# GpSimd output sums of the full attention: their place in the query-block loop and after it

A Trainium2 kernel in raw Bass, reviewed for correctness before it was run.

## The reference

~~~python
import math
import jax, jax.numpy as jnp
from jax import lax
import numpy as np
D_MODEL = 1024
BATCH = 1
SEQ = 1024
DEPTH = 1
ML_H = 4
ML_HD = D_MODEL // 8
ML_W = ML_H * ML_HD
ML_CONV = 4
ML_CHUNK = 64
ATT_H = 8
ATT_KV = 2
ATT_HD = 64
ATT_W = ATT_H * ATT_HD
WINDOW = 128
ATT_BLOCK = WINDOW
ROPE_THETA = 10000.0
MIX_W = ML_W + ATT_W
IN_COLS = 4 * ML_W + 2 * ML_H + ATT_W + 2 * ATT_KV * ATT_HD
D_FF = 2816
FFN_CONV = 3
N_MOD = 6
RMS_EPS = 1e-6
def rms_norm(x, g):
    xf = x.astype(jnp.float32)
    y = xf * lax.rsqrt(jnp.mean(xf * xf, axis=-1, keepdims=True) + RMS_EPS)
    return (y * g.astype(jnp.float32)).astype(x.dtype)
def causal_dwconv(x, w, b):
    k_len, ch = w.shape
    y = lax.conv_general_dilated(
        x, w[:, None, :].astype(x.dtype), window_strides=(1,),
        padding=((k_len - 1, 0),), dimension_numbers=("NWC", "WIO", "NWC"),
        feature_group_count=ch)
    return y + b.astype(x.dtype)
def rope(x, pos):
    half = x.shape[-1] // 2
    inv = ROPE_THETA ** (-jnp.arange(half, dtype=jnp.float32) / half)
    ang = pos.astype(jnp.float32)[:, None] * inv[None, :]
    cos = jnp.cos(ang)[None, :, None, :]
    sin = jnp.sin(ang)[None, :, None, :]
    xf = x.astype(jnp.float32)
    x1, x2 = xf[..., :half], xf[..., half:]
    return jnp.concatenate([x1 * cos - x2 * sin, x2 * cos + x1 * sin], axis=-1)
def sliding_window_attention(q, k, v, sinks):
    B, S, H, D = q.shape
    G = k.shape[2]
    R = H // G
    nb = S // ATT_BLOCK
    qb = q.reshape(B, nb, ATT_BLOCK, G, R, D)
    kb = k.reshape(B, nb, ATT_BLOCK, G, D)
    vb = v.reshape(B, nb, ATT_BLOCK, G, D)
    pad = ((0, 0), (1, 0), (0, 0), (0, 0), (0, 0))
    kband = jnp.concatenate([jnp.pad(kb, pad)[:, :-1], kb], axis=2)
    vband = jnp.concatenate([jnp.pad(vb, pad)[:, :-1], vb], axis=2)
    s = jnp.einsum('bnqgrd,bnkgd->bngrqk', qb, kband) * (1.0 / math.sqrt(D))
    qi = jnp.arange(ATT_BLOCK)[:, None] + ATT_BLOCK
    kj = jnp.arange(2 * ATT_BLOCK)[None, :]
    rel = qi - kj
    band = (rel >= 0) & (rel < WINDOW)
    kpos = jnp.arange(nb)[:, None, None] * ATT_BLOCK + kj[None] - ATT_BLOCK
    valid = band[None] & (kpos >= 0)
    s = jnp.where(valid[None, :, None, None], s, -jnp.inf)
    sk = sinks.astype(jnp.float32).reshape(G, R)[None, None, :, :, None, None]
    m = jnp.maximum(jnp.max(s, axis=-1, keepdims=True), sk)
    p = jnp.exp(s - m)
    denom = jnp.sum(p, axis=-1, keepdims=True) + jnp.exp(sk - m)
    p = p / denom
    o = jnp.einsum('bngrqk,bnkgd->bnqgrd', p, vband)
    return o.reshape(B, S, H, D)
def mlstm_chunkwise(q, k, v, i_pre, logf):
    B, S, H, D = q.shape
    L = ML_CHUNK
    nc = S // L
    to_c = lambda t: t.reshape(B, nc, L, H, D).transpose(1, 0, 3, 2, 4)
    to_cg = lambda t: t.reshape(B, nc, L, H).transpose(1, 0, 3, 2)
    causal = jnp.tril(jnp.ones((L, L), dtype=bool))
    def step(carry, xs):
        C, n, m = carry
        qc, kc, vc, ic, fc = xs
        b = jnp.cumsum(fc, axis=-1)
        dmat = jnp.where(causal, b[..., :, None] - b[..., None, :] + ic[..., None, :], -jnp.inf)
        m_inter = b + m[..., None]
        m_t = jnp.maximum(m_inter, jnp.max(dmat, axis=-1))
        w_inter = jnp.exp(m_inter - m_t)
        sqk = jnp.einsum('bhtd,bhsd->bhts', qc, kc) * jnp.exp(dmat - m_t[..., None])
        num = jnp.einsum('bhts,bhsd->bhtd', sqk, vc) + \
            w_inter[..., None] * jnp.einsum('bhvk,bhtk->bhtv', C, qc)
        den = jnp.sum(sqk, axis=-1) + w_inter * jnp.einsum('bhk,bhtk->bht', n, qc)
        h = num / jnp.maximum(jnp.abs(den), jnp.exp(-m_t))[..., None]
        b_last = b[..., -1]
        g = b_last[..., None] - b + ic
        m_new = jnp.maximum(b_last + m, jnp.max(g, axis=-1))
        decay = jnp.exp(b_last + m - m_new)
        ws = jnp.exp(g - m_new[..., None])
        C_new = decay[..., None, None] * C + jnp.einsum('bhsv,bhsk->bhvk', vc * ws[..., None], kc)
        n_new = decay[..., None] * n + jnp.einsum('bhs,bhsk->bhk', ws, kc)
        return (C_new, n_new, m_new), h
    init = (jnp.zeros((B, H, D, D), jnp.float32), jnp.zeros((B, H, D), jnp.float32),
            jnp.zeros((B, H), jnp.float32))
    _, hs = lax.scan(step, init, (to_c(q), to_c(k), to_c(v), to_cg(i_pre), to_cg(logf)))
    return hs.transpose(1, 0, 3, 2, 4).reshape(B, S, H, D)
def token_mixer(h, w_in, ml_conv_w, ml_conv_b, ml_i_b, ml_f_b, ml_norm_g,
                attn_sinks, attn_norm_g, w_out):
    B, S, _ = h.shape
    proj = h @ w_in
    cuts = [2 * ML_W, 3 * ML_W, 4 * ML_W, 4 * ML_W + 2 * ML_H, 4 * ML_W + 2 * ML_H + ATT_W]
    qk_ml, v_ml, o_ml, gates, q_at, kv_at = jnp.split(proj, cuts, axis=-1)
    qk_ml = jax.nn.silu(causal_dwconv(qk_ml, ml_conv_w, ml_conv_b)).astype(jnp.float32)
    q_ml = qk_ml[..., :ML_W].reshape(B, S, ML_H, ML_HD)
    k_ml = qk_ml[..., ML_W:].reshape(B, S, ML_H, ML_HD) * (1.0 / math.sqrt(ML_HD))
    v_ml = v_ml.astype(jnp.float32).reshape(B, S, ML_H, ML_HD)
    gates = gates.astype(jnp.float32)
    i_pre = gates[..., :ML_H] + ml_i_b.astype(jnp.float32)
    logf = jax.nn.log_sigmoid(gates[..., ML_H:] + ml_f_b.astype(jnp.float32))
    h_ml = mlstm_chunkwise(q_ml, k_ml, v_ml, i_pre, logf)
    h_ml = rms_norm(h_ml, ml_norm_g)
    h_ml = h_ml * jax.nn.sigmoid(o_ml.astype(jnp.float32).reshape(B, S, ML_H, ML_HD))
    h_ml = h_ml.reshape(B, S, ML_W).astype(h.dtype)
    pos = jnp.arange(S)
    q_at = rope(q_at.reshape(B, S, ATT_H, ATT_HD), pos)
    k_at = rope(kv_at[..., :ATT_KV * ATT_HD].reshape(B, S, ATT_KV, ATT_HD), pos)
    v_at = kv_at[..., ATT_KV * ATT_HD:].astype(jnp.float32).reshape(B, S, ATT_KV, ATT_HD)
    o_at = sliding_window_attention(q_at, k_at, v_at, attn_sinks).reshape(B, S, ATT_W)
    o_at = rms_norm(o_at, attn_norm_g).astype(h.dtype)
    return jnp.concatenate([h_ml, o_at], axis=-1) @ w_out
def conv_ffn(h, w_up, conv_w, conv_b, w_down):
    u = causal_dwconv(h @ w_up, conv_w, conv_b)
    g, val = u[..., :D_FF], u[..., D_FF:]
    return (jax.nn.gelu(g, approximate=True) * val) @ w_down
def first_inputs(seed: int = 0) -> dict:
    key = jax.random.key(seed)
    ks = jax.random.split(key, 24)
    f32 = jnp.float32
    nrm = lambda k, shp, s: jax.random.normal(k, shp, f32) * s
    gain = lambda k, shp: 1.0 + 0.05 * jax.random.normal(k, shp, f32)
    L = DEPTH
    f_bias = jnp.linspace(3.0, 6.0, ML_H, dtype=f32)[None, :] + nrm(ks[7], (L, ML_H), 0.1)
    return {
        "x": nrm(ks[0], (BATCH, SEQ, D_MODEL), 1.0),
        "c": nrm(ks[1], (BATCH, D_MODEL), 1.0),
        "w_ada": nrm(ks[2], (L, D_MODEL, N_MOD * D_MODEL), 0.5 * D_MODEL ** -0.5),
        "b_ada": nrm(ks[3], (L, N_MOD * D_MODEL), 0.02),
        "pre_mix_g": gain(ks[4], (L, D_MODEL)),
        "w_in": nrm(ks[5], (L, D_MODEL, IN_COLS), D_MODEL ** -0.5),
        "ml_conv_w": nrm(ks[6], (L, ML_CONV, 2 * ML_W), ML_CONV ** -0.5),
        "ml_conv_b": nrm(ks[8], (L, 2 * ML_W), 0.02),
        "ml_i_b": nrm(ks[9], (L, ML_H), 0.1),
        "ml_f_b": f_bias,
        "ml_norm_g": gain(ks[10], (L, ML_H, ML_HD)),
        "attn_sinks": nrm(ks[11], (L, ATT_H), 1.0),
        "attn_norm_g": gain(ks[12], (L, ATT_W)),
        "w_out": nrm(ks[13], (L, MIX_W, D_MODEL), MIX_W ** -0.5),
        "post_mix_g": gain(ks[14], (L, D_MODEL)),
        "pre_ffn_g": gain(ks[15], (L, D_MODEL)),
        "w_up": nrm(ks[16], (L, D_MODEL, 2 * D_FF), D_MODEL ** -0.5),
        "ffn_conv_w": nrm(ks[17], (L, FFN_CONV, 2 * D_FF), FFN_CONV ** -0.5),
        "ffn_conv_b": nrm(ks[18], (L, 2 * D_FF), 0.02),
        "w_down": nrm(ks[19], (L, D_FF, D_MODEL), D_FF ** -0.5),
        "post_ffn_g": gain(ks[20], (L, D_MODEL)),
    }
def first_block(x, c, w_ada, b_ada, pre_mix_g, w_in, ml_conv_w, ml_conv_b, ml_i_b,
              ml_f_b, ml_norm_g, attn_sinks, attn_norm_g, w_out, post_mix_g,
              pre_ffn_g, w_up, ffn_conv_w, ffn_conv_b, w_down, post_ffn_g):
    c_act = jax.nn.silu(c)
    for l in range(DEPTH):
        mod = c_act @ w_ada[l] + b_ada[l]
        sh1, sc1, g1, sh2, sc2, g2 = [t[:, None, :] for t in jnp.split(mod, N_MOD, axis=-1)]
        h = rms_norm(x, pre_mix_g[l]) * (1.0 + sc1) + sh1
        y = token_mixer(h, w_in[l], ml_conv_w[l], ml_conv_b[l], ml_i_b[l], ml_f_b[l],
                        ml_norm_g[l], attn_sinks[l], attn_norm_g[l], w_out[l])
        x = x + g1 * rms_norm(y, post_mix_g[l])
        h = rms_norm(x, pre_ffn_g[l]) * (1.0 + sc2) + sh2
        y = conv_ffn(h, w_up[l], ffn_conv_w[l], ffn_conv_b[l], w_down[l])
        x = x + g2 * rms_norm(y, post_ffn_g[l])
    return x
HEAD_DIM = 64
N_Q_HEADS = 8
N_KV_HEADS = 2
Q_PER_KV = N_Q_HEADS // N_KV_HEADS
ATTN_WIDTH = N_Q_HEADS * HEAD_DIM
KV_WIDTH = N_KV_HEADS * HEAD_DIM
ROPE_PAIRS = HEAD_DIM // 4
Q_BLOCK = 128
POOL_WINDOWS = (2, 4, 8, 16)
N_POOL_GROUPS = len(POOL_WINDOWS)
POOL_WIDTH = D_MODEL - ATTN_WIDTH
POOL_GROUP_DIM = POOL_WIDTH // N_POOL_GROUPS
MIX_WIDTH = ATTN_WIDTH + POOL_WIDTH
IN_WIDTH = ATTN_WIDTH + 2 * KV_WIDTH + POOL_WIDTH
D_FF_2 = ((8 * D_MODEL // 3 + 255) // 256) * 256
GRID_W = 64
EPS = 1e-6
def rmsnorm(x, g):
    xf = x.astype(jnp.float32)
    y = xf * lax.rsqrt(jnp.mean(xf * xf, axis=-1, keepdims=True) + EPS)
    return (y * g.astype(jnp.float32)).astype(x.dtype)
def rope_1d(x, ang):
    xf = x.astype(jnp.float32)
    x1, x2 = jnp.split(xf, 2, axis=-1)
    c = jnp.cos(ang)[None, :, None, :]
    s = jnp.sin(ang)[None, :, None, :]
    return jnp.concatenate([x1 * c - x2 * s, x2 * c + x1 * s], axis=-1).astype(x.dtype)
def axial_rope(x, ang_row, ang_col):
    xr, xc = jnp.split(x, 2, axis=-1)
    return jnp.concatenate([rope_1d(xr, ang_row), rope_1d(xc, ang_col)], axis=-1)
def attention_mixer(q, k, v, q_g, k_g, ang_row, ang_col):
    B, S, _ = q.shape
    q = q.reshape(B, S, N_Q_HEADS, HEAD_DIM)
    k = k.reshape(B, S, N_KV_HEADS, HEAD_DIM)
    v = v.reshape(B, S, N_KV_HEADS, HEAD_DIM)
    q = axial_rope(rmsnorm(q, q_g), ang_row, ang_col)
    k = axial_rope(rmsnorm(k, k_g), ang_row, ang_col)
    n_blk = S // Q_BLOCK
    qb = q.reshape(B, n_blk, Q_BLOCK, N_KV_HEADS, Q_PER_KV, HEAD_DIM).transpose(1, 0, 2, 3, 4, 5)
    scale = HEAD_DIM ** -0.5
    def block(qblk):
        s = jnp.einsum('bqkgd,bskd->bkgqs', qblk, k).astype(jnp.float32) * scale
        p = jax.nn.softmax(s, axis=-1)
        return jnp.einsum('bkgqs,bskd->bqkgd', p.astype(v.dtype), v)
    o = lax.map(block, qb)
    return o.transpose(1, 0, 2, 3, 4, 5).reshape(B, S, ATTN_WIDTH)
def pool_mixer(u, pool_w, pool_b, pool_scale):
    B, S, _ = u.shape
    ug = u.reshape(B, S, N_POOL_GROUPS, POOL_GROUP_DIM)
    uf = ug.astype(jnp.float32)
    csum = jnp.concatenate([jnp.zeros_like(uf[:, :1]), jnp.cumsum(uf, axis=1)], axis=1)
    t = jnp.arange(S)
    pooled = []
    for g, w in enumerate(POOL_WINDOWS):
        lo = jnp.clip(t - w // 2, 0, S)
        hi = jnp.clip(t - w // 2 + w, 0, S)
        cnt = (hi - lo).astype(jnp.float32)[None, :, None]
        cg = csum[:, :, g, :]
        mean = (cg[:, hi] - cg[:, lo]) / cnt
        pooled.append(mean - uf[:, :, g, :])
    pooled = jnp.stack(pooled, axis=1).astype(u.dtype)
    y = jnp.einsum('bgsc,gcd->bsgd', pooled, pool_w) + pool_b[None, None]
    return y.reshape(B, S, POOL_WIDTH) * pool_scale
def second_inputs(seed: int = 0) -> dict:
    key = jax.random.key(seed)
    ks = jax.random.split(key, 14)
    f32 = jnp.float32
    def nrm(k, shape, fan_in):
        return jax.random.normal(k, shape, f32) * fan_in ** -0.5
    def gain(k, shape):
        return 1.0 + 0.05 * jax.random.normal(k, shape, f32)
    res_scale = (2 * DEPTH) ** -0.5
    return {
        "x": jax.random.normal(ks[0], (BATCH, SEQ, D_MODEL), f32),
        "norm1_g": gain(ks[1], (DEPTH, D_MODEL)),
        "w_in": nrm(ks[2], (DEPTH, D_MODEL, IN_WIDTH), D_MODEL),
        "q_norm_g": gain(ks[3], (DEPTH, HEAD_DIM)),
        "k_norm_g": gain(ks[4], (DEPTH, HEAD_DIM)),
        "pool_w": nrm(ks[5], (DEPTH, N_POOL_GROUPS, POOL_GROUP_DIM, POOL_GROUP_DIM), POOL_GROUP_DIM),
        "pool_b": 0.02 * jax.random.normal(ks[6], (DEPTH, N_POOL_GROUPS, POOL_GROUP_DIM), f32),
        "pool_scale": gain(ks[7], (DEPTH, POOL_WIDTH)),
        "w_out": nrm(ks[8], (DEPTH, MIX_WIDTH, D_MODEL), MIX_WIDTH) * res_scale,
        "norm2_g": gain(ks[9], (DEPTH, D_MODEL)),
        "w_gate": nrm(ks[10], (DEPTH, D_MODEL, D_FF_2), D_MODEL),
        "w_up": nrm(ks[11], (DEPTH, D_MODEL, D_FF_2), D_MODEL),
        "w_down": nrm(ks[12], (DEPTH, D_FF_2, D_MODEL), D_FF_2) * res_scale,
    }
def second_block(x, norm1_g, w_in, q_norm_g, k_norm_g, pool_w, pool_b, pool_scale,
              w_out, norm2_g, w_gate, w_up, w_down):
    B, S, _ = x.shape
    rows = S // GRID_W
    row = jnp.repeat(jnp.arange(rows), GRID_W).astype(jnp.float32)
    col = (jnp.arange(S) % GRID_W).astype(jnp.float32)
    inv_freq = ROPE_THETA ** (-jnp.arange(ROPE_PAIRS, dtype=jnp.float32) / ROPE_PAIRS)
    ang_row = row[:, None] * inv_freq[None, :]
    ang_col = col[:, None] * inv_freq[None, :]
    splits = [ATTN_WIDTH, ATTN_WIDTH + KV_WIDTH, ATTN_WIDTH + 2 * KV_WIDTH]
    for l in range(DEPTH):
        h = rmsnorm(x, norm1_g[l])
        proj = h @ w_in[l]
        q, k, v, u = jnp.split(proj, splits, axis=-1)
        a = attention_mixer(q, k, v, q_norm_g[l], k_norm_g[l], ang_row, ang_col)
        p = pool_mixer(u, pool_w[l], pool_b[l], pool_scale[l])
        x = x + jnp.concatenate([a, p], axis=-1) @ w_out[l]
        h = rmsnorm(x, norm2_g[l])
        x = x + (jax.nn.silu(h @ w_gate[l]) * (h @ w_up[l])) @ w_down[l]
    return x
def setup_inputs(seed=0):
    out = dict(first_inputs(seed))
    for name, value in second_inputs(seed + 1).items():
        if name != "x":
            out[name + "_2"] = value
    return out
def reference(
    x, c, w_ada, b_ada, pre_mix_g, w_in, ml_conv_w, ml_conv_b, ml_i_b, ml_f_b, ml_norm_g,
    attn_sinks, attn_norm_g, w_out, post_mix_g, pre_ffn_g, w_up, ffn_conv_w, ffn_conv_b, w_down,
    post_ffn_g, norm1_g_2, w_in_2, q_norm_g_2, k_norm_g_2, pool_w_2, pool_b_2, pool_scale_2,
    w_out_2, norm2_g_2, w_gate_2, w_up_2, w_down_2,
):
    x = first_block(
        x, c, w_ada, b_ada, pre_mix_g, w_in, ml_conv_w, ml_conv_b, ml_i_b, ml_f_b, ml_norm_g,
        attn_sinks, attn_norm_g, w_out, post_mix_g, pre_ffn_g, w_up, ffn_conv_w, ffn_conv_b,
        w_down, post_ffn_g,
    )
    return second_block(
        x, norm1_g_2, w_in_2, q_norm_g_2, k_norm_g_2, pool_w_2, pool_b_2, pool_scale_2, w_out_2,
        norm2_g_2, w_gate_2, w_up_2, w_down_2,
    )
_drawn_inputs = setup_inputs
def setup_inputs(seed=0):
    import zlib
    import numpy as np
    out = dict(_drawn_inputs(seed))
    spreads = {}
    factors = {'pre_mix_g': 3.751,
     'ml_conv_b': 8.0,
     'ml_i_b': 200.0,
     'ml_norm_g': 7.46,
     'attn_sinks': 8.0,
     'attn_norm_g': 4.042,
     'post_mix_g': 3.787,
     'pre_ffn_g': 2.773,
     'ffn_conv_b': 6.994,
     'post_ffn_g': 3.962,
     'norm1_g_2': 2.774,
     'q_norm_g_2': 8.0,
     'k_norm_g_2': 8.0,
     'pool_b_2': 6.442,
     'pool_scale_2': 3.127,
     'norm2_g_2': 7.709}
    for name, (base, spread) in spreads.items():
        noise = np.random.default_rng([zlib.crc32(name.encode()), seed]).standard_normal(out[name].shape)
        drawn = base * np.exp(spread * noise) if base else spread * noise
        out[name] = __import__('jax').numpy.asarray(drawn.astype(out[name].dtype))
    for name, factor in factors.items():
        out[name] = (out[name] * factor).astype(out[name].dtype)
    return out
~~~

## The kernel before

This version passed the check below.

Parts that the change does not touch are left out, as marked.

~~~python
import math
from contextlib import ExitStack
import concourse.bass as bass
from concourse import mybir
F32 = mybir.dt.float32
F32R = mybir.dt.float32r
ALU = mybir.AluOpType
ACT = mybir.ActivationFunctionType
AX = mybir.AxisListType
P = 128
D = 1024
T = 1024
DK = D // P
NB = T // P
HALF = 512
FF = 2816
FT = FF // P
ML_H = 4
ML_W = ML_H * P
GATE_COL = 4 * ML_W
EPS = 1e-6
NEG = -1e30
SC = 0.125
RING = 4
RAW = 2
AHEAD = 2
T_IN = 0
N_IN = 22
T_OUT = T_IN + N_IN
T_FF = T_OUT + DK
# ... lines 31 to 34 left out
N_TILES = T_FF2 + 4
PAR_ROWS = [
# ... lines 37 to 42 left out
PAR = {}
# ... lines 44 to 47 left out
class At:
# ... lines 49 to 52 left out
    def val(self, mul=1, add=0):
        return self.off * mul + add if self.i is None else self.i * (self.per * mul) + (self.off * mul + add)
    def half(self, mul=1, add=0):
        return At(self.off // 2, self.i, self.per // 2).val(mul, add)
# ... lines 57 to 79 left out
def block_kernel(nc, a, out):
    ctx = ExitStack()
    with ctx:
        def sb(name, shape, dt=F32):
            return ctx.enter_context(nc.sbuf_tensor(name, shape, dt))
        sems, cleared = {}, []
        def sem(name):
            if name not in sems:
                sems[name] = cleared.pop() if cleared else ctx.enter_context(nc.semaphore(name))
# ... lines 89 to 108 left out
        with nc.sbuf_tensor("selF", [P, ML_H, P], F32) as select_rows, nc.sbuf_tensor("bandR", [P, 2, 2 * P], F32R) as bandR, \
             nc.sbuf_tensor("gateR", [P, 2, DK, 64], F32R) as gateR, nc.sbuf_tensor("gateF", [P, DK, 64], F32) as gateF:
# ... lines 111 to 114 left out
        with nc.sbuf_tensor("row_hi", [P, RING * D], F32) as row_hi:
            pass
        whi = sb("whi", [P, RING, D], F32R)
        with nc.sbuf_tensor("row_lo", [P, RING * D], F32) as row_lo:
            pass
        wlo = sb("wlo", [P, RING, D], F32R)
        with nc.sbuf_tensor("chunk_work", [P, DK * T], F32) as chunk_work:
            pass
        hhi = sb("hhi", [P, DK, T], F32R)
        with nc.sbuf_tensor("lead_work", [P, DK * T], F32) as lead_work:
# ... lines 125 to 127 left out
        FREE_KB = 71
        ATT_KB = 6
        with nc.sbuf_tensor("arena_lead", [P, (FREE_KB - 32 - ATT_KB) * 256], F32), \
             nc.sbuf_tensor("query_operand", [P, ATT_KB * 256], F32R) as att_r, \
             nc.sbuf_tensor("hid_hi", [P, 4, T], F32R) as hidhi, \
             nc.sbuf_tensor("hid_lo", [P, 4, T], F32R) as hidlo:
            pass
        with nc.sbuf_tensor("sum_hi", [P, DK, T], F32R) as sum_hi, nc.sbuf_tensor("sum_lo", [P, DK, T], F32R) as sum_lo:
# ... lines 136 to 145 left out
        ps = [ctx.enter_context(nc.psum_tensor(f"ps{i}", [P, T], F32)) for i in range(4)]
        up, down = ps[0:2], ps[2:4]
        quad = [up[0], up[1], down[0], down[1]]
        x_park = nc.dram_tensor("x_park", (P, DK, T), F32, kind="Internal").ap()
        spill = nc.dram_tensor("spill", (P, 6, T), F32, kind="Internal").ap()
        q_parts = nc.dram_tensor("query_parts", (P, NB, 4, 2, P), F32, kind="Internal").ap()
# ... lines 152 to 304 left out
        ADA_FIRST = 2
# ... lines 306 to 318 left out
        LN_EXP = "natural_log_exp_and_others"
        def coef_col(c, k):
            return coef[:, 8 * c + k:8 * c + k + 1]
        class Norm:
            def __init__(self, name, src, gain, shift, y=None, y_gain=None, x_in=None, x_back=None, given=None, park=True):
# ... lines 324 to 327 left out
                self.x_sum, self.log_done, self.rstd_done = sem(name + "_added"), sem(name + "_logs"), sem(name + "_rstd")
                self.parked, self.scaled = sem(name + "_x_parked"), sem(name + "_scaled")
                self.op_hi, self.op_lo = sem(name + "_hi"), sem(name + "_lo")
                self.rounds = 2 if y is not None else 1
                self.sums = [given] if y is None else [given, up[0][:, :]]
                self.rstd = [cbuf[:, 2, :], cbuf[:, 3, :]]
            def sp(self, sp):
                if self.park:
                    if self.y is not None:
                        sp.wait_ge(self.x_sum, DK)
                    sp.dma_start(x_park, self.src).then_inc(self.parked, 16)
# ... lines 339 to 342 left out
            def act(self, act):
# ... lines 344 to 353 left out
                for k in range(DK):
                    act.wait_ge(self.scaled, last * DK + k + 1)
                    if self.shift is None:
                        ins = nc.scalar.activation(hhi[:, k, :], cbuf[:, k % 2, :], ACT.Copy)
                    else:
# ... lines 359 to 369 left out
            def dve(self, dve):
                src, y, last = self.src, self.y, self.rounds - 1
                if y is not None:
                    dve.wait_ge(self.rstd_done, 1)
                    for k in range(DK + 1):
                        if k < DK:
                            nc.vector.scalar_tensor_tensor(out=y[:, k, :], in0=y[:, k, :], scalar=self.y_gain(k),
                                                           in1=self.rstd[0], op0=ALU.mult, op1=ALU.mult)\
                              .then_inc(self.scaled, 1)
                        if k == 1:
                            dve.wait_ge(self.x_back, 16)
                        if k >= 1:
                            dve.wait_ge(self.scaled, k)
                            nc.vector.tensor_tensor(src[:, k - 1, :], self.x_in[:, k - 1, :], y[:, k - 1, :],
                                                    ALU.add).then_inc(self.x_sum, 1)
                dve.wait_ge(self.rstd_done, last + 1)
                for k in range(DK + 1):
                    if k < DK:
                        if k >= 2:
                            dve.wait_ge(self.op_lo, k - 1)
                        nc.vector.scalar_tensor_tensor(out=cbuf[:, k % 2, :], in0=src[:, k, :], scalar=self.gain(k),
                                                       in1=self.rstd[last], op0=ALU.mult, op1=ALU.mult)\
                          .then_inc(self.scaled, 1)
                    if k >= 1:
                        j = k - 1
                        dve.wait_ge(self.op_hi, j + 1)
                        if self.shift is None:
                            ins = nc.vector.tensor_tensor(hlo[:, j, :], cbuf[:, j % 2, :],
                                                          hhi[:, j, :].bitcast(F32), ALU.subtract)
# ... lines 399 to 406 left out
        with nc.Block("setup") as block:
            @block.gpsimd
            def _(pool):
                ch = Chain(pool, s_pool, pool_n)
                for m in (par_in, identF, onesF, pairF, rotA, rotB, causal, selF, band):
                    ch.step(nc.gpsimd.memset(m[tuple([slice(None)] * len(m.shape))], 1.0 if m is onesF else 0.0))
                ch.step(nc.gpsimd.memset(eps, EPS))
                ch.wait()
# ... lines 415 to 558 left out
        class HalfNorm:
            def __init__(self, name, src, gain, shift, full, y=None, y_gain=None, x_in=None, x_back=None,
                         scaled_y=None, keep=None, back_parts=1):
                self.scaled_y, self.keep, self.back_parts = scaled_y, keep, back_parts
                self.shifted = sem(name + "_shifted") if keep is not None and shift is not None else None
                self.src, self.gain, self.shift, self.full = src, gain, shift, full
                self.y, self.y_gain, self.x_in, self.x_back = y, y_gain, x_in, x_back
                self.rounds = 2 if y is not None else 1
                self.squared = [sem(f"{name}_squares{r}") for r in range(self.rounds)]
                self.added = [sem(f"{name}_squares_added{r}") for r in range(self.rounds)]
                self.summed = [sem(f"{name}_sums{r}") for r in range(self.rounds)]
                self.rstd_done = [sem(f"{name}_rstd{r}") for r in range(self.rounds)]
                self.log_done, self.logs = sem(name + "_logs"), 0
                self.scaled, self.op_hi, self.op_lo = (sem(name + x) for x in ("_scaled", "_hi", "_lo"))
                self.parked = sem(name + "_x_parked")
                if self.rounds == 2:
                    self.y_scaled, self.x_sum = (sem(name + x) for x in ("_y_scaled", "_added"))
            def operand(self, k, tok):
                return cbuf[:, k % 2, tok] if self.keep is None else self.keep[:, k, tok]
            def sums(self, r, h):
                return up[r][:, half(h)]
# ... lines 580 to 651 left out
            def dve_operands(self, dve, h, ks):
                tok, n0 = half(h), h * DK
                for k in ks:
                    if k == 0:
                        dve.wait_ge(self.rstd_done[-1], h + 1)
                    if k < DK:
                        if k >= 2 and self.keep is None:
                            dve.wait_ge(self.op_lo, n0 + k - 1)
                        nc.vector.scalar_tensor_tensor(out=self.operand(k, tok), in0=self.src[:, k, tok], scalar=self.gain(k),
                                                       in1=self.rstd(self.rounds - 1, h), op0=ALU.mult,
                                                       op1=ALU.mult).then_inc(self.scaled, 1)
                    if k >= 1:
                        j = k - 1
                        dve.wait_ge(self.op_hi, n0 + j + 1)
                        if self.shift is None or self.shifted:
                            ins = nc.vector.tensor_tensor(hlo[:, j, tok], self.operand(j, tok),
                                                          hhi[:, j, tok].bitcast(F32), ALU.subtract)
# ... lines 669 to 673 left out
            def act_operands(self, act, h, ks):
                tok = half(h)
                for k in ks:
                    act.wait_ge(self.scaled, h * DK + k + 1)
                    if self.shifted:
                        nc.scalar.activation(self.operand(k, tok), self.operand(k, tok), ACT.Identity, bias=self.shift(k))\
                          .then_inc(self.shifted, 1)
                        act.wait_ge(self.shifted, h * DK + k + 1)
                    if self.shift is None or self.shifted:
                        ins = nc.scalar.activation(hhi[:, k, tok], self.operand(k, tok), ACT.Copy)
                    else:
# ... lines 685 to 727 left out
        LATE = len(late_row)
# ... lines 729 to 732 left out
        LATE_FROM = 8
# ... lines 734 to 739 left out
        rows_dram = nc.dram_tensor("gate_rows", (ML_H, T), F32, kind="Internal").ap()
        gains_dram = nc.dram_tensor("gain_rows", (ML_H, T), F32, kind="Internal").ap()
        gains_stored = sem("gain_rows_stored")
        KEY_SCALE = math.log(float(P) ** -0.5)
# ... lines 744 to 756 left out
        ROPED = (0, 2, 3, 4, 5)
# ... lines 758 to 767 left out
        EXP_FROM = 18
# ... lines 769 to 1037 left out
        VA = P + 1
        work_at = [0]
        def work(*shape):
# ... lines 1041 to 1043 left out
            return v.rearrange("p (a b) -> p a b", b=shape[1]) if len(shape) == 2 else v
        weights_, key_tok, scaled = ([work(ML_H, P) for _ in range(2)] for _ in range(3))
        gate_tok = [work(ML_H, P) for _ in range(3)]
        value_tok, value_w, state = ([work(ML_H, VA) for _ in range(2)] for _ in range(3))
# ... lines 1048 to 1051 left out
        THREE = 3 * VA
# ... lines 1053 to 1069 left out
        c_turned, c_tokens, c_weights, c_values, c_gain = (
            sem("chunk_" + x) for x in ("turned", "tokens", "weights", "values", "gains"))
        c_main, c_update, c_out = (sem("chunk_" + x) for x in ("outputs", "update", "out_turned"))
        c_state, c_zero, c_last, c_den, c_sq, c_log, c_rstd, c_scaled, c_done, c_gained = (
            sem("chunk_" + x) for x in ("state", "ones", "last_head", "den", "squares", "logs", "rstd", "scaled",
                                        "done", "gained"))
        def chunk_sp(sp, first_query):
# ... lines 1077 to 1164 left out
        def chunk_pe(pe, keys):
# ... lines 1166 to 1176 left out
            def update(c):
# ... lines 1178 to 1185 left out
                mm.then_inc(c_update, 1)
            def outputs(c):
                pe.wait_ge(c_weights, c + 1)
                pe.wait_ge(c_tokens, c + 1)
# ... lines 1190 to 1203 left out
            def turn_back(c):
# ... lines 1205 to 1207 left out
                for h in range(ML_H):
                    mm = nc.tensor.transpose(ps_t[:, h, :], scaled[c % 2][:, h, :], identF[:, :])
                mm.then_inc(c_out, 1)
            pe.wait_ge(conv, 8)
# ... lines 1212 to 1217 left out
            for c in range(NB):
                outputs(c)
                if c >= 2:
                    turn_back(c - 2)
# ... lines 1222 to 1229 left out
        def chunk_dve(dve, keys):
# ... lines 1231 to 1264 left out
            def scale(c):
# ... lines 1266 to 1270 left out
                dve.wait_ge(c_scaled_by, c + 1)
                nc.vector.tensor_tensor(scaled[c % 2][:, 0:3, :], ps_main[c % 2][:, :, 0:P],
                                        v[:, 0:3].unsqueeze(2).to_broadcast([P, 3, P]), ALU.mult)
                nc.vector.tensor_scalar(scaled[c % 2][:, 3, :], last_head[c % 2][:, 0:P], v[:, 3:4], None, ALU.mult)\
                  .then_inc(c_scaled, 1)
            def gated(c):
# ... lines 1277 to 1305 left out
        def attention(name, full, stage, ka, va, mix=None, following=None):
# ... lines 1307 to 1330 left out
            st = sb(name + "_stats", [P, 2, 24])
            units = 4 if full else 1
            per_n = 2 * units
            names = ["keys", "klo", "zeros", "vturned", "vhi", "vlo", "scores", "neg_max", "exp", "recip", "scaled",
                     "turned", "p_hi", "p_lo", "pv", "out"]
            names += ["out_copy"] if full else ["stat", "sum", "band", "sinks", "sink_arg"]
            S = {x: sem(f"{name}_{x}") for x in names}
# ... lines 1338 to 1392 left out
            def mixing(n, at):
                return not full and n.i is None and n.off == at
            def norm(n, e):
                return (n, e) if e < per_n else (n + 1, e - per_n)
            def unit(n, e):
                return At(n.off * per_n + e, n.i, n.per * per_n)
            def group(n, e):
                return At(n.off * 2 + e // units, n.i, n.per * 2)
            def ge(eng, s, at, add=0):
                if at.off + add > 0:
                    eng.wait_ge(s, at.val(add=add))
            def tokens(n):
                return bass.ds(n.val(P), P)
            def closes(e):
                return e % units == units - 1
            def half_of(pt, e, h):
                if full:
                    return pt.rearrange("p k (r q) -> p k r q", q=P)[:, 4 * h:4 * h + 4, e % 4, :]
                return pt[:, h, :]
            def half_src(h):
                v = ps_t[:, h * HALF:(h + 1) * HALF]
                return v.rearrange("p (k q) -> p k q", q=P) if full else v
            def gr_before(n, e):
                if e > 0:
                    return group(n, e - 1) if closes(e - 1) else None
                return None if n.off == 0 and n.i is None else group(n, 0) + (-1)
            def group_under(n, e):
                if not full:
                    return gr_before(n, e)
                if e < units and n.off == 0 and n.i is None:
                    return None
                return group(n, e) + (-1)
            def gr_closed(n, e):
                if not full:
                    return gr_before(n, e)
                return group_under(n, e) if closes(e) else None
            def side(gr):
                return (gr.off % 2) if full else 0
            parts = 4 if full else 1
            first_block = At(0)
            with nc.Block(name) as block:
                def gpsimd_program(pool):
                    def band(n):
                        ge(pool, S["pv"], At(2 * n.off, n.i, 2 * n.per), -2)
                        nc.gpsimd.tensor_copy(vband[n.off % 2],
                                              lflat[:, bass.ds(n.val(256, o), 512)]).then_inc(S["band"], 1)
                    def outputs(n, gr, g):
                        pool.wait_ge(S["out_copy"], gr.val(add=1))
                        for half in range(2):
                            o_, t_ = (v[0:64, :].rearrange("p (j s t) -> p j s t", s=2, t=P)[:, :, half, :] for v in (osum, otmp))
                            ins = nc.gpsimd.tensor_tensor(qa[64 * half:64 * half + 64, 2 * g:2 * g + 2, tokens(n)],
                                                          o_, t_, ALU.add)
                        ins.then_inc(S["out"], 1)
                        pool.wait_ge(S["out"], gr.val(add=1))
                    def ahead():
                        lead.pool(pool)
                        if not full:
                            pool.wait_ge(S["vlo"], 1)
                            band(At(0))
                            mix.pool_high(pool, 0)
                    def body(n, more):
                        for e in range(per_n):
                            u, sl = unit(n, e), e % 2
                            pool.wait_ge(S["recip"], u.val(add=1))
                            q = 1 if full else 4
                            p = prob[sl].rearrange("p (r k) -> p r k", k=T // q)
                            nc.gpsimd.tensor_tensor(p, p, st[:, sl, 16:16 + q].unsqueeze(2).to_broadcast([P, q, T // q]),
                                                    ALU.mult).then_inc(S["scaled"], 1)
                            if mixing(n, 0):
                                mix.pool_high(pool, 1 + e)
                            if mixing(n, 5) and e == 0:
                                pool.wait_ge(S["out"], NB)
                            if mixing(n, 5) or mixing(n, 6):
                                mix.pool_square(pool, 2 * (n.off - 5) + e)
                            if mixing(n, 6) and e == 0:
                                mix.pool_add(pool, 0)
                            if mixing(n, 7) and e == 0:
                                mix.pool_add(pool, 1)
                            gr = gr_closed(n, e)
                            if gr is not None and full:
                                outputs(n if e >= units else n + (-1), gr, 1 - e // units)
                        if not full and more:
                            band(n + 1)
                        if not full and not more:
                            clear(pool, used_up)
                    query_blocks(pool, ahead, body)
                    if full:
                        outputs(At(NB - 1), group(At(NB - 1), per_n - 1), 1)
                        lead.pool_last(pool)
                        following.pool(pool)
                if full:
                    block.gpsimd(gpsimd_program)
                q_in = [[sem(f"{name}_queries{j}_{b}") for b in range(2)] for j in range(parts)]
                @block.sync
                def _(sp):
                    def fetch(n):
                        q = qsts[n.off % 2].rearrange("p j s t -> p (j s t)").bitcast(F32)
                        w = 1024 // parts
                        src = q_parts[:, bass.ds(n.val(), 1), :, :, :].rearrange("p n j s t -> p (n j s t)")
                        ge(sp, S["scores"], unit(n, 0), -per_n)
                        if n.off == 1:
                            sp.wait_ge(S["scores"], 1)
                        for j in range(parts):
                            if full and n.off == 0 and n.i is None:
                                lead.sp_query(sp, j)
                            sp.dma_start(q[:, j * w:(j + 1) * w], src[:, j * w:(j + 1) * w]).then_inc(q_in[j][n.off % 2], 16)
                    def body(n, more):
                        if more:
                            fetch(n + 1)
                    if full:
                        lead.sp(sp)
                        query_blocks(sp, lambda: fetch(first_block), body)
                        following.sp(sp)
                    else:
                        lead.sp(sp, lambda: fetch(first_block))
                        query_blocks(sp, lambda: None, body)
                @block.scalar
                def _(act):
                    def exponentials(n, e):
                        n, e = norm(n, e)
                        u, sl = unit(n, e), e % 2
                        act.wait_ge(S["neg_max"], u.val(add=1))
                        ge(act, S["turned"], At(2 * u.off, u.i, 2 * u.per), -2)
                        if full:
                            nc.scalar.activation(prob[sl], up[sl][:, :], ACT.Exp, bias=st[:, sl, 4:5],
                                                 accum_out=st[:, sl, 8:9]).then_inc(S["exp"], 1)
                        else:
                            for r in range(4):
                                nc.scalar.activation(prob[sl][:, r * wk:(r + 1) * wk], up[sl][:, r * wk:(r + 1) * wk],
                                                     ACT.Exp, scale=SC, bias=st[:, sl, 4 + r:5 + r],
                                                     accum_out=st[:, sl, 8 + r:9 + r])
                            act.wait_ge(S["sink_arg"], u.val(add=1))
                            nc.scalar.activation(st[:, sl, 12:16], st[:, sl, 12:16], ACT.Exp).then_inc(S["exp"], 1)
                    def ahead():
                        lead.act(act)
                        exponentials(At(0), 0)
                    def body(n, more):
                        for e in range(per_n):
                            if full and n.off == 0 and n.i is None:
                                lead.act_unit(act, e)
                            if e + 1 < per_n or more:
                                exponentials(n, e + 1)
                            u, gr = unit(n, e), group(n, e)
                            if mixing(n, 7) and e == 1:
                                mix.act_first_root(act)
                            if e % units == 0:
                                ge(act, S["pv"], gr, -1)
                            for h in range(2):
                                act.wait_ge(S["turned"], u.val(2, h + 1))
                                nc.scalar.activation(half_of(pths[(e // units) % 2], e, h), half_src(h),
                                                     ACT.Copy).then_inc(S["p_hi"], 1)
                            gr = gr_closed(n, e)
                            if gr is not None and full:
                                copy_out(gr)
                            elif gr is not None:
                                take_out(n if e else n + (-1), gr, ((e - 1) // units) % 2)
                        if not more and full:
                            mix.act_early(act)
                            copy_out(group(n, per_n - 1))
                        elif not more:
                            take_out(n, group(n, per_n - 1), 1)
                    def take_out(n, gr, g):
                        act.wait_ge(S["pv"], gr.val(add=1))
                        for half in range(2):
                            o_ = ps_o[side(gr)][0:64, :].rearrange("p (j s t) -> p j s t", s=2, t=P)[:, :, half, :]
                            ins = nc.scalar.activation(qa[64 * half:64 * half + 64, 2 * g:2 * g + 2, tokens(n)], o_,
                                                       ACT.Copy)
                        ins.then_inc(S["out"], 1)
                    def copy_out(gr):
                        act.wait_ge(S["pv"], gr.val(add=1))
                        ge(act, S["out"], gr)
                        nc.scalar.activation(otmp[0:64, :], ps_o[side(gr)][64:128, :], ACT.Copy)
                        nc.scalar.activation(osum[0:64, :], ps_o[side(gr)][0:64, :], ACT.Copy).then_inc(S["out_copy"], 1)
                    query_blocks(act, ahead, body)
                    if full:
# ... lines 1568 to 1571 left out
                def _(pe):
                    def scores(n, e, first=False):
# ... lines 1574 to 1586 left out
                        else:
                            mask = 0 if n.off == 0 and n.i is None else 1
                            keys = bass.ds(n.val(P), 2 * P)
                            for pr in range(2):
# ... lines 1591 to 1601 left out
                    def turn(n, e):
                        u, sl = unit(n, e), e % 2
                        pe.wait_ge(S["scaled"], u.val(add=1))
                        for h in range(2):
                            ge(pe, S["p_lo"], At(2 * u.off + h, u.i, 2 * u.per), -1)
# ... lines 1607 to 1611 left out
                            mm.then_inc(S["turned"], 1)
                    def values(gr, g, last, keys=range(nkc)):
                        if keys[0] == 0:
                            pe.wait_ge(S["p_lo"], last.val(2, 2))
                            ge(pe, S["out"], gr, -1 if full else 0)
                        if not full:
                            pe.wait_ge(S["band"], gr.half(1, 1))
                        o_ = ps_o[side(gr)]
                        for k in keys:
                            if full:
# ... lines 1622 to 1626 left out
                            else:
                                v = vband[(gr.off // 2) % 2][:, (2 * k + g) * P:(2 * k + g + 1) * P]
                                v_lo, v_hi = v[:, 0:64], v[:, 64:128]
                                nc.tensor.matmul(o_[0:64, :], v_hi, pths[g][:, k, :], start=(k == 0), stop=False)
# ... lines 1631 to 1647 left out
                    def body(n, more):
                        for e in range(per_n):
                            if full and n.off == 0 and n.i is None:
                                if e == 2:
                                    pe.wait_ge(S["klo"], 2)
                                if e == units:
                                    pe.wait_ge(pooling.biased, 3)
                            if e + 2 < per_n or more:
                                scores(n, e + 2)
                            if mixing(n, 7) and e == 1:
# ... lines 1658 to 1661 left out
                            turn(n, e)
                            if full and n.off == 0 and n.i is None:
                                lead.pe_unit(pe, e)
                            if group_under(n, e) is not None:
                                if full:
                                    part = e % units
                                    values(group_under(n, e), 1 - e // units, unit(n, e) + (-1),
                                           range(2 * part, 2 * part + 2))
                                else:
                                    values(gr_before(n, e), ((e - 1) // units) % 2, unit(n, e) + (-1))
                        if not more and not full:
                            mix.pe_tile(pe, 1)
                        if not more:
                            values(group(n, per_n - 1), 1, unit(n, per_n - 1))
                    query_blocks(pe, ahead, body)
                    if full:
                        following.pe(pe)
                @block.vector
                def _(dve):
# ... lines 1681 to 1707 left out
                    def split_probs(n, e):
                        u = unit(n, e)
                        i = (e // units) % 2
                        for h in range(2):
                            dve.wait_ge(S["p_hi"], u.val(2, h + 1))
# ... lines 1713 to 1729 left out
                    def body(n, more):
                        for e in range(per_n):
                            if full and n.off == 0 and n.i is None:
                                lead.dve_unit(dve, e)
                            if e + 1 < per_n or more:
                                reciprocals(*norm(n, e + 1))
                            if e + 2 < per_n or more:
                                maxima(n, e + 2)
                            split_probs(n, e)
# ... lines 1739 to 1781 left out
        class Mix:
# ... lines 1783 to 1796 left out
            def pool_high(self, pool, j):
                nc.gpsimd.tensor_copy(hhi[:, j, :], self.tile(j)).then_inc(self.op_hi, 1)
# ... lines 1799 to 1847 left out
            def act(self, act):
# ... lines 1849 to 1851 left out
                nc.scalar.activation(hhi[:, 3, :], self.tile(3), ACT.Copy).then_inc(self.op_hi, 1)
# ... lines 1853 to 1861 left out
            def low(self, dve, j):
                dve.wait_ge(self.op_hi, j + 1)
                nc.vector.tensor_tensor(hlo[:, j, :], self.tile(j), hhi[:, j, :].bitcast(F32), ALU.subtract)\
# ... lines 1865 to 1993 left out
        class SplitFeedForward:
            PAIRS = FT
            Q = FT // 2
            SUM_AT = {1: 2, 2: 3, 4: 1, 6: 4}
            T_AT = {1: (0, 0), 3: (0, 1), 2: (4, 1), 4: (4, 0)}
            T_OF = {1: 2, 2: 3, 4: 1, 5: 4}
            T_SPLITS = [(i, k) for k in range(4) for i in (1, 3, 2)] + [(4, k) for k in range(4)]
            DOWN = (("11", None, None, 0), ("12", None, None, 1), ("22", None, None, 6), ("sum", None, None, 4),
                    ("21", "11", ALU.subtract, 5), ("21", "22", ALU.add, 3), ("12", "sum", ALU.subtract, 2))
            UNITS = 7 * Q
            SUMS_FROM = 4 * Q
            X_PARTS = ((0, 1), (4, 1), (4, 0), (0, 0))
            X_UNITS = (12, 14, 16, 18) + tuple(range(3 * Q + 1, 3 * Q + 9)) + (45, 47, 49, 51)
            BEHIND = (3, 7, 7, 7, 7, 4)
            IN_LAST = {3: (0, 1), 4: (2, 3), 5: (4,), 6: (5, 6)}
            COL1 = 1
            FIRST = tuple(range(7))
            def __init__(self, name, base, y, lead, norm, gate_w, val_w, v0, down_w, finish):
# ... lines 2012 to 2017 left out
                self.hid_blocks = nc.dram_tensor(name + "_blocks", (7, self.Q, P, HALF), F32, kind="Internal").ap()
                self.down_sums = nc.dram_tensor(name + "_sums", (self.Q, P, HALF), F32, kind="Internal").ap()
# ... lines 2020 to 2099 left out
            def store_hidden(self, sp, q):
                F = self.F
# ... lines 2102 to 2109 left out
            def store_hidden_sums(self, sp, q):
                F = self.F
# ... lines 2112 to 2140 left out
            def sp(self, sp):
                F = self.F
# ... lines 2143 to 2261 left out
            def pe(self, pe):
                F = self.F
# ... lines 2264 to 2298 left out
            def act_gate(self, act, p):
                act.wait_ge(self.norm.scaled, 2 * DK)
                multiplied(act, At(self.base + 2 * p))
                nc.scalar.activation(self.gate_of(p), quad[2 * p][:, :], ACT.Silu).then_inc(self.F["gate"], 1)
            def act_second_gate(self, act, j):
                F = self.F
# ... lines 2305 to 2420 left out
            def dve_ended(self, dve, i):
                F = self.F
# ... lines 2423 to 2516 left out
            def pool_operands(self, pool, k):
                F = self.F
# ... lines 2519 to 2542 left out
            def pool(self, pool):
                F = self.F
# ... lines 2545 to 2567 left out
        band_park = nc.dram_tensor("band_park", (P, 2, 2 * P), F32, kind="Internal").ap()
        class ConvFeedForward(SplitFeedForward):
            COL1 = 0
            FIRST = (0, 3, 6, 1, 2, 4, 5)
            TAIL = ("x_in", "tap0", "step0", "conv0", "tap", "step", "conv", "gelu", "prod", "band")
# ... lines 2573 to 2613 left out
            def sp(self, sp):
                F = self.F
# ... lines 2616 to 2675 left out
            def act_taps(self, act, p):
                act.wait_ge(self.norm.scaled, 2 * DK)
                for t in range(2):
                    multiplied(act, At(self.base + 2 * p + t))
# ... lines 2680 to 2947 left out
            def dve_ended(self, dve, i):
                F = self.F
# ... lines 2950 to 3011 left out
        PADT = T + 16
# ... lines 3013 to 3018 left out
        class Pooling:
# ... lines 3020 to 3035 left out
            def sums(self, pool, g, n):
# ... lines 3037 to 3041 left out
                for lv in range(g + 1):
                    d = 1 << lv
                    span -= d
                    self.link(pool, nc.gpsimd.tensor_tensor(nxt[:, 0:span], cur[:, 0:span], cur[:, d:d + span], ALU.add))
                    cur, nxt = nxt, (two if nxt is one else one)
                return cur[:, 8 - (1 << g):8 - (1 << g) + T], nxt[:, 0:T - 16]
            def ends(self, pool, g, s):
# ... lines 3049 to 3286 left out
        class Operands:
# ... lines 3288 to 3292 left out
            def hi(self, act, j):
# ... lines 3294 to 3297 left out
                nc.scalar.activation(hhi[:, j, :], self.tile(j), ACT.Copy).then_inc(self.op_hi, 1)
            def low(self, dve, j):
                dve.wait_ge(self.op_hi, self.order.index(j) + 1)
                nc.vector.tensor_tensor(hlo[:, j, :], self.tile(j), hhi[:, j, :].bitcast(F32), ALU.subtract)\
# ... lines 3302 to 3423 left out
        retired = retire("attn_")
        for x in ("keys", "klo", "zeros", "vturned", "vhi", "vlo", "scores", "neg_max", "exp", "recip", "scaled",
                  "turned", "p_hi", "p_lo", "pv", "out", "out_copy", "queries0_0", "queries0_1", "queries1_0", "queries1_1", "queries2_0", "queries2_1", "queries3_0", "queries3_1"):
            sem("attn2_" + x)
# ... lines 3428 to 3435 left out
        class Output:
            EARLY, LATE = range(NB // 2, NB), range(NB // 2)
# ... lines 3438 to 3505 left out
_INS = ["x", "c", "w_ada", "b_ada", "pre_mix_g", "w_in", "ml_conv_w", "ml_conv_b", "ml_i_b", "ml_f_b", "ml_norm_g",
# ... lines 3507 to 3509 left out
def position_tables():
# ... lines 3511 to 3515 left out
    one = _np.tile(ang1, (4, 1))
# ... lines 3517 to 3519 left out
    two = _np.tile(_np.concatenate([row, row, col, col]), (2, 1))
# ... lines 3521 to 3526 left out
def kernel(**inputs):
# ... lines 3528 to 3534 left out
    for name, v in given.items():
        arrays[f"in_{name}"] = v
        args[name] = nc.dram_tensor(f"in_{name}", v.shape, mybir.dt.from_np(v.dtype), kind="ExternalInput").ap()
    out = nc.dram_tensor("out", (1, T, D), F32, kind="ExternalOutput").ap()
# ... lines 3539 to 3542 left out
~~~

## The change

In the full attention, GpSimd multiplies each unit's probabilities by the reciprocals, and also adds the two halves of each finished output group into `qa`. Until now the add came at the unit where ScalarE had only just copied the group out, so GpSimd stalled there and delayed the next unit's scaling. The change moves each add two units later, to the second unit of the following half block, behind a wait on that unit's own scaling. The first block then emits no output, and the last block's two groups are added after the loop.

~~~diff
--- before.py
+++ after.py
@@ -1467,18 +1467,20 @@
                             if mixing(n, 6) and e == 0:
                                 mix.pool_add(pool, 0)
                             if mixing(n, 7) and e == 0:
                                 mix.pool_add(pool, 1)
-                            gr = gr_closed(n, e)
-                            if gr is not None and full:
-                                outputs(n if e >= units else n + (-1), gr, 1 - e // units)
+                            if full and e % units == 1 and not (n.off == 0 and n.i is None):
+                                pool.wait_ge(S["scaled"], u.val(add=1))
+                                outputs(n + (-1), group(n, 0) + (-2 if e < units else -1), e // units)
                         if not full and more:
                             band(n + 1)
                         if not full and not more:
                             clear(pool, used_up)
                     query_blocks(pool, ahead, body)
                     if full:
-                        outputs(At(NB - 1), group(At(NB - 1), per_n - 1), 1)
+                        pool.wait_ge(S["scaled"], NB * per_n)
+                        for e in (0, units):
+                            outputs(At(NB - 1), group(At(NB - 1), e), e // units)
                         lead.pool_last(pool)
                         following.pool(pool)
                 if full:
                     block.gpsimd(gpsimd_program)
~~~

## The check

The check is the build for the chip, then a run in the instruction-level simulator with its race detector on. The run must end, and the outputs must be finite and agree with the reference within bounds. The ways it can end:

A. it passes
B. a data race: two accesses to the same memory (SBUF, PSUM or DRAM) that nothing orders, a PSUM bank conflict among them
C. a semaphore race: a wait that different increments can meet, or an increment or clear that is not ordered with a wait and can change what the wait sees
D. deadlock or hang: instructions wait on each other for ever, whether the build finds the cycle, the simulator stops, or the run times out
E. NaN or inf turns up in an output or on the way
F. wrong values: finite, but they differ from the reference by more than the check allows
G. a read of memory that was never written or still holds another tile's data, or an access out of bounds
H. the build refuses the kernel: no space, an operand or instruction that the hardware rules do not allow, or a check of the builder such as low-precision accumulation
I. the chip stops the program with an error

## The review, before the run

For `full`, `units` is 4 and `per_n` is 8. Block n owns groups 2n and 2n+1.

**Group, token and head indices.**
- Before: unit 3 summed group 2n-1 and unit 7 summed group 2n.
- After: unit 1 takes `group(n, 0) + (-2)`, which is 2n-2 with g = 0. Unit 5 takes 2n-1 with g = 1. Both use tokens of n-1.
- Blocks 1 to 7 cover groups 0 to 13. The tail loop `for e in (0, units)` adds 14 and 15 with tokens of block 7.
- That is 16 groups, each once and in ascending order. `S["out"]` therefore counts as before, and a wait on one of its values means the same groups.

**`osum` and `otmp`, one buffer each.** ScalarE writes them in `copy_out`, behind `ge(act, S["out"], gr)`. GpSimd reads them behind `pool.wait_ge(S["out_copy"], gr.val(add=1))`.
- `copy_out(2n-1)` at ScalarE (n,3) needs out >= 2n-1, given by GpSimd at (n,1).
- `copy_out(2n)` at (n,7) needs out >= 2n, given at (n,5).
- Both producers come before the scaling that ScalarE's own unit depends on, so the order also holds through `scaled` and `turned`.

**`ps_o`, two sides.** This deserves the least trust. Previously `scaled` of (n,4) already implied that group 2n-1 was summed. Now TensorE may write group 2n while ScalarE still reads group 2n-1.
- The sides alternate with `gr.off % 2`, and each holds 512 fp32 columns, one 2 KiB bank. The new overlap is therefore between different banks.
- The old tail already allowed this overlap: `values(15)` could run beside `copy_out(14)`.
- Reuse of a side: `values(2n)` at (n,4) needs group 2n-2 drained, and GpSimd does that at (n,1). `values(2n-1)` at (n,0) needs 2n-3, done at (n-1,5).
- `ge` emits no wait when `at.off + add` is 0, which could happen inside a register loop. `turn` still waits on `scaled` of the same unit, and GpSimd issues that scaling only after `pool.wait_ge(S["out"], gr.val(add=1))`. The order holds either way.

**Deadlock.**
- GpSimd (n,1) waits for `out_copy` >= 2n-1, from ScalarE (n-1,7). That needs `pv` from TensorE (n-1,7), which needs scaling of (n-1,7), already issued.
- GpSimd (n,5) waits for ScalarE (n,3) and TensorE (n,3), which need scaling only up to (n,3).
- TensorE (n,4) needs out >= 2n-1 from GpSimd (n,1). Nothing there waits on TensorE (n,4).
- Tail: ScalarE finishes `copy_out(14)` in (7,7) before `mix.act_early` and `copy_out(15)`. GpSimd sums 14 (`out_copy` >= 15), which releases `copy_out(15)` (out >= 15), and then sums 15. No cycle.

**The new waits on `scaled`.** Only the probability multiply increments it, once per unit, so its final value is 8 × 8 = 64 = `NB * per_n`. Inside the loop GpSimd waits for a value that its preceding instruction produces. No other increment can satisfy the wait early.

**First block.** No output is emitted. `copy_out(0)` at (0,7) finds the buffers free, and (1,1) sums it. `copy_out(1)` at (1,3) needs out >= 1, given by then.

**`prob`, `pths`, `st`, query staging.** GpSimd can now run across a group boundary as it already did inside a group. `prob` is still guarded by `turned`, `pths` by `ge(act, S["pv"], gr, -1)`, and the query slots by `S["scores"]`.

**`qa`.** It is written later than before, which is safer for earlier readers. Final readers outside the excerpt see the same final count. `lead.pool_last` still follows group 15.

**Windowed attention.** The new branches require `full`. The removed branch did nothing when `full` was false.

**Register values.** `u.val(add=1)`, `n + (-1)` and a negative offset on a group are forms already in use. `gr` is not used after the removed lines.

**Numerics.** Operands and arithmetic are unchanged.

The remaining doubt is in omitted code: a consumer that relied on `scaled` to imply an earlier output sum.

A 0.91, B 0.03, C 0.01, D 0.03, E 0.00, F 0.01, G 0.005, H 0.005, I 0.00

Forecast: A.

## The result

The version passed the check.

## An earlier try

An earlier version of this change deadlocked:

~~~text
DeadlockException: Deadlock detected!
simulate(): machine quiescent with 17 timeline(s) still parked — deadlock:
  core 0 I-14957: parked on DeviceAcquire { device: Engine { engine: PE, component: WAIT_STAGE }, role: OTHER, parts: DeviceParts { mask: 65535, mode: 0 } }
  core 0 I-14957: parked on SemWait { wait: SyncWait { sync_type: semaphore, id: 230, ant_name: Some("attn_neg_max"), wait_mode: sem_ge_reg, wait_value: None, wait_reg: Some("PE_tmp_14954") }, receive_overhead_ns: 29 }
  core 0 I-14958: parked on DeviceAcquire { device: Engine { engine: PE, component: WAIT_STAGE }, role: OTHER, parts: DeviceParts { mask: 65535, mode: 0 } }
  core 0 I-14959: parked on DeviceAcquire { device: Engine { engine: PE, component: WAIT_STAGE }, role: OTHER, parts: DeviceParts { mask: 65535, mode: 0 } }
  core 0 I-14960: parked on DeviceAcquire { device: Engine { engine: PE, component: WAIT_STAGE }, role: OTHER, parts: DeviceParts { mask: 65535, mode: 0 } }
  core 0 I-14962: parked on DeviceAcquire { device: Engine { engine: PE, component: WAIT_STAGE }, role: OTHER, parts: DeviceParts { mask: 65535, mode: 0 } }
[cut]
~~~

From that version to this one:

~~~diff
--- before.py
+++ after.py
@@ -1462,30 +1462,30 @@
                                 mix.pool_high(pool, 1 + e)
                             if mixing(n, 5) and e == 0:
                                 pool.wait_ge(S["out"], NB)
                             if mixing(n, 5) or mixing(n, 6):
                                 mix.pool_square(pool, 2 * (n.off - 5) + e)
                             if mixing(n, 6) and e == 0:
                                 mix.pool_add(pool, 0)
                             if mixing(n, 7) and e == 0:
                                 mix.pool_add(pool, 1)
-                            if full and e % units == 2:
-                                b = e - 2
-                                gr = gr_closed(n, b)
-                                if gr is not None:
-                                    outputs(n if b >= units else n + (-1), gr, 1 - b // units)
+                            if full and e % units == 1 and not (n.off == 0 and n.i is None):
+                                pool.wait_ge(S["scaled"], u.val(add=1))
+                                outputs(n + (-1), group(n, 0) + (-2 if e < units else -1), e // units)
                         if not full and more:
                             band(n + 1)
                         if not full and not more:
                             clear(pool, used_up)
                     query_blocks(pool, ahead, body)
                     if full:
-                        outputs(At(NB - 1), group(At(NB - 1), per_n - 1), 1)
+                        pool.wait_ge(S["scaled"], NB * per_n)
+                        for e in (0, units):
+                            outputs(At(NB - 1), group(At(NB - 1), e), e // units)
                         lead.pool_last(pool)
                         following.pool(pool)
                 if full:
                     block.gpsimd(gpsimd_program)
                 q_in = [[sem(f"{name}_queries{j}_{b}") for b in range(2)] for j in range(parts)]
                 @block.sync
                 def _(sp):
                     def fetch(n):
                         q = qsts[n.off % 2].rearrange("p j s t -> p (j s t)").bitcast(F32)
~~~

## Which parts matter

Each of these was run through the same check:

- the change without its part at lines 1471 to 1473 (from `gr = gr_closed(n, e)`) of the kernel before: failed with a data race ("RaceCondition: Single-core race (core 0) / WRITE(arena) without proper synchronization with prior op READ(arena) which is Activation instruction #1279, but this WRITE is only synchronized with Activation instructions through #1276. / Prior Instruction I-9265 : ACT Activation wait:S[attn_neg_max]>=15 out=[dt.float32r@hhi_set:[[8192, 128], [1, 1024]]] in=[dt.float32@arena_set+4096:[[18176, 128], [1, 1024]], 0, 1, 0] func=ActivationFunctionType.Copy  update:S[gate_hi]++1")
- the change without its part at lines 1480 to 1480 (from `outputs(At(NB - 1), group(At(NB - 1), per_n - 1), 1)`) of the kernel before: deadlocked ("DeadlockException: Deadlock detected! / simulate(): machine quiescent with 52 timeline(s) still parked — deadlock: /   core 0 I-15559: parked on DeviceAcquire { device: Engine { engine: PE, component: WAIT_STAGE }, role: OTHER, parts: DeviceParts { mask: 65535, mode: 0 } }")

## Why

The two edited places hold because together they sum each group exactly once and in order. In the loop, unit 1 of block n sums group 2n-2 and unit 5 sums 2n-1, so blocks 1 to 7 cover groups 0 to 13. The tail `for e in (0, units)` adds 14 and 15. That gives 16 increments of `S["out"]`, each value still standing for the same group.

**Tail left old: 14 is missing.** GpSimd's only output sum after the loop is then that of group 15, which waits for `out_copy` at 16. The increment to 16 comes from ScalarE's `copy_out(15)`, and that first waits `ge(act, S["out"], gr)` for 15. The loop gives 14, and the increment to 15 would be the sum of group 14, which no line issues. GpSimd and ScalarE wait on each other. The run deadlocked. The printed line shows only TensorE's wait stage.

**Loop left old: 14 comes twice.** The old branch sums 2n-1 at unit 3 and 2n at unit 7, so it already reaches 14, and the tail sums 14 again. The count would run to 17, and `qa` columns that a reader may already hold as finished are written once more. The run reported a write into the arena against an earlier ScalarE copy of 1024 columns into `hhi`. The write is not named. Semaphores are recycled by `cleared.pop()`. If the 23 names of the first attention are handed out in reverse, the sixteenth new name, `attn2_out`, gets the slot called `attn_neg_max`. The reader's `attn_neg_max>=15` would then mean "group 14 is summed", which fits the second sum of 14 as the writer. `retire` is left out, so this is an inference.

**Earlier try: the branch never fired.** It tested `e % units == 2` and passed `b = e - 2`, which is 0 or 4. In full mode `gr_closed` returns a group only where `closes` holds, at 3 and 7. No group was summed in the loop. The waiters are in the loop, `copy_out` on ScalarE and `ge(pe, S["out"], gr, -1)` in `values`. The only increment stands after GpSimd's loop, and GpSimd cannot get there, since its own `S["recip"]` waits depend on the stalled engines. TensorE was printed parked on `attn_neg_max`, which under the same inference is `out`.

**`osum`, `otmp` and the `ps_o` sides.** `copy_out(2n-1)` at ScalarE (n,3) overwrites buffers that GpSimd reads at (n,1). Even where `ge` emits no wait because the offset is not positive, the order holds. `outputs` ends with `pool.wait_ge(S["out"], gr.val(add=1))`, and GpSimd issues the scaling of (n,2) and later only after it. ScalarE (n,3) needs `turned`, which needs `scaled`, of (n,3). The same chain covers (n,5) against (n,7), and TensorE's `values` at (n,4) and (n,0). With the sum of 2n-2 placed after the multiply of unit 3, or that of 2n-1 after the multiply of unit 7, `copy_out` would lose this implied order and rest on `ge` alone. That was not run.

**Not settled.** No run leaves out either wait on `S["scaled"]` by itself; each part-run drops one together with the rest of its part. The in-loop one waits for the multiply just before it. Whether `ge` ever drops a wait for a value above 0 depends on `query_blocks`, which is left out. That the edit saves time is not shown either.

## On a chip

The pass does not show speed on a chip: the Trainium skill's GPSIMD Engine Reference says GpSimd shares its SBUF interfaces with VectorE, so the moved sums may meet other Vector instructions and stall differently. The overlap, new inside the loop, of TensorE writing one `ps_o` side while ScalarE reads the other is safe only if the sides lie in different banks or quadrants, as the skill's PSUM page on bank collisions requires; the lines placing `ps_o` are left out, and only the simulator pass speaks for it.

## The review in hindsight

The forecast was right. The deciding step was the count: "Blocks 1 to 7 cover groups 0 to 13. The tail loop `for e in (0, units)` adds 14 and 15". The two part-runs bear it out: with either part left old, group 14 is missing or doubled, and the run fails.

The ordering argument was also sound, in particular the remark that `ge` may emit no wait and that `scaled` still orders the reuse.

One claim went further than the printed code. The review says each `ps_o` side is "one 2 KiB bank" and that the overlap is "therefore between different banks". The slices show 512 columns per side, but their placement in PSUM is not printed. The pass agrees with the claim without proving it.

## What to carry to other kernels

When a step is moved later in a software pipeline, list which item each trip handles and what the tail handles, and check that the union has every item once. Here the run with one group missing deadlocked, and the run with one group repeated reported a data race. When a step's trigger is re-timed, evaluate the guard at the trips it can now take: the earlier try asked `gr_closed` at units 0 and 4, where it always returns nothing. Treat the loop edit and the tail edit as one change, since each fails without the other.
